# A change to a kernel

A Trainium2 kernel in raw Bass. Each change is traced through the code before it is run; then its result is given, and at the end why.

## The inputs

From the reference program:

~~~python
D_MODEL = 1024
BATCH = 1
SEQ = 256
DEPTH = 2
N_MIXERS = 2
N_META = 16
GRID_W = 64
NA_KH = 8
NA_KW = 16
NA_HEADS = 16
NA_HEAD_DIM = D_MODEL // NA_HEADS
DA_HEADS = 8
DA_HEAD_DIM = D_MODEL // (2 * DA_HEADS)
T5_BUCKETS = 32
T5_MAX_DIST = 128
Q_BLOCK = 128
D_FF = int(math.ceil(8 * D_MODEL / 3 / 128)) * 128
FFN_RES = 0.5
RMS_EPS = 1e-6
N_A_LAYERS = (DEPTH + 1) // 2
N_B_LAYERS = DEPTH // 2
DEPTH_2 = 1
MIX_WIDTH = D_MODEL
ATT_HEADS = 8
ATT_HEAD_DIM = 64
ATT_W = ATT_HEADS * ATT_HEAD_DIM
ROPE_DIM = ATT_HEAD_DIM // 4
ROPE_THETA = 500000.0
MOBA_BLOCK = 256
MOBA_TOPK = 3
Q_BLOCK_2 = 64
MLSTM_HEADS = 4
MLSTM_QK_DIM = 64
MLSTM_V_DIM = 128
ML_QK_W = MLSTM_HEADS * MLSTM_QK_DIM
ML_V_W = MLSTM_HEADS * MLSTM_V_DIM
MLSTM_CHUNK = 64
D_FF_2 = 4 * D_MODEL
EPS = 1e-6
IN_SPLITS = (ATT_W, ATT_W, ATT_W, ML_QK_W, ML_QK_W, ML_V_W, ML_V_W, MLSTM_HEADS, MLSTM_HEADS)
IN_WIDTH = 3 * ATT_W + 2 * ML_QK_W + 2 * ML_V_W + 2 * MLSTM_HEADS
_drawn_inputs = setup_inputs
def setup_inputs(seed=0):
    out = dict(first_inputs(seed))
    for name, value in second_inputs(seed + 1).items():
        if name != "x":
            out[name + "_2"] = value
    return out
def setup_inputs(seed=0):
    import zlib
    import numpy as np
    out = dict(_drawn_inputs(seed))
    spreads = {}
    factors = {'da_subln_g': 3.53,
     'g_mix_pre_2': 3.539,
     'b_igate_2': 64.0,
     'g_mlstm_out_2': 74.02,
     'g_mix_post_2': 16.738,
     'g_mlp_pre_2': 54.027,
     'g_mlp_post_2': 80.216}
    for name, (base, spread) in spreads.items():
        noise = np.random.default_rng([zlib.crc32(name.encode()), seed]).standard_normal(out[name].shape)
        drawn = base * np.exp(spread * noise) if base else spread * noise
        out[name] = __import__('jax').numpy.asarray(drawn.astype(out[name].dtype))
    for name, factor in factors.items():
        out[name] = (out[name] * factor).astype(out[name].dtype)
    return out
~~~

## The kernel

This version passes the check below. Parts that the changes do not touch are left out, as marked.

~~~python
import math
from contextlib import ExitStack
import numpy as np
import concourse.bass as bass
from concourse import mybir
ALU = mybir.AluOpType
ACT = mybir.ActivationFunctionType
AX_X = mybir.AxisListType.X
F32 = mybir.dt.float32
F32R = mybir.dt.float32r
I32 = mybir.dt.int32
P = 128
D = 1024
DC = D // P
NX = 256
NM = 16
NT = NX + NM
# ... lines 18 to 22 left out
GRID_W, GRID_H, NA_KH, NA_KW = 64, 4, 8, 16
# ... lines 24 to 29 left out
CW = PANEL_COLS
SLOTS = 4
FFN_PARTS = ((0, 6), (6, 5), (11, 6), (17, 5))
MLP_PARTS = ((0, 8), (8, 8), (16, 8), (24, 8))
FULL = 8
# ... lines 35 to 43 left out
G_COLS = 165
SUBS = [
# ... lines 46 to 49 left out
NA, DA, MIX, MLP = 1, 4, 6, 7
# ... lines 51 to 60 left out
SPLIT_IN, SPLIT_HEADS = split_counts()
class Phase:
    def __init__(self, panel, group, panels, groups):
        self.p0, self.a0, self.panels, self.groups = panel, group, panels, groups
# ... lines 65 to 78 left out
PHASES = phases()
# ... lines 80 to 88 left out
    ph = PHASES[phase_index]
# ... lines 90 to 93 left out
def program(nc, A, out):
    with ExitStack() as ctx:
        def sem(name):
            return ctx.enter_context(nc.semaphore(name))
        start = (nc.sbuf_base + 63) // 64 * 64
        cursor = [start]
        def sb(name, shape, dt=F32, at=None):
            cur = cursor if at is None else at
            t = nc.alloc_sbuf_tensor_at(name, shape, dt, offset=cur[0])
            cur[0] += (4 * int(np.prod(shape[1:])) + 63) // 64 * 64
            return t
        w_lo = sb("w_lo", [P, SLOTS, FULL * CW], F32R, [cursor[0]])
        raw = sb("raw", [P, SLOTS, FULL * CW])
        w_hi = sb("w_hi", [P, SLOTS, FULL * CW], F32R)
        h = sb("h", [P, DC, NT])
        x_hi_at = cursor[0]
        x_hi = sb("x_hi", [P, DC, NT], F32R)
        x_lo_at = cursor[0]
        x_lo = sb("x_lo", [P, DC, NT], F32R)
# ... lines 113 to 115 left out
        z_at = cursor[0] - 8 * NT * 4
# ... lines 117 to 120 left out
        sd = sb("sd", [P, NT])
        floor = sb("floor", [P, NT])
        gains = sb("gains", [P, G_COLS])
# ... lines 124 to 152 left out
        cosined = sb("cosined", [P, DC, NX], F32, c)
        c = [x_hi_at]
        ml_num = sb("ml_num", [P, 4, 2, P + 2], F32, c)
        c = [x_hi_at]
# ... lines 157 to 162 stand in the diff
        c = [region + 2 * (FF2 // P) * NX * 4]
        out_rows = sb("out_rows", [P, 2, D], F32, c)
        scaled_rows = sb("scaled_rows", [P, 2, D], F32, c)
        assert c[0] <= end
        c = [y_at]
        gain_wide = sb("gain_wide", [P, D], F32, c)
        assert c[0] <= z_at
# ... lines 170 to 242 left out
        aux = ctx.enter_context(nc.psum_tensor("aux", [P, 4, 512], F32))
# ... lines 244 to 249 left out
        raw_full = [sem(f"raw_full{i}") for i in range(SLOTS)]
        w_hi_ready = sem("w_hi_ready")
        w_lo_ready = sem("w_lo_ready")
        hi_piece = sem("hi_piece")
        lo_piece = sem("lo_piece")
        panel_used = sem("panel_used")
        acc_free = sem("acc_free")
        x_hi_ready = sem("x_hi_ready")
        x_ready = sem("x_ready")
        h_ready = sem("h_ready")
        half_done = sem("half_done")
        h_scaled = sem("h_scaled")
        sq_ready = sem("sq_ready")
        sq_added = sem("sq_added")
# ... lines 264 to 269 stand in the diff
        silu_ready = sem("silu_ready")
        hidf_ready = sem("hidf_ready")
# ... lines 272 to 358 left out
        def source(phase_index, i, j):
            k, second = divmod(phase_index, 2)
            k0, nk = parts_of(phase_index)[j]
            if k in (NA, DA, MIX):
                first = {NA: A["na_w_qkv"][0], DA: A["da_w_qkv"][0], MIX: A["w_in_2"][0]}[k]
# ... lines 364 to 409 left out
            return aux[:, (c + 2) % 4, 0:NX]
        def additions(event):
# ... lines 412 to 417 stand in the diff
            shared = True if n % 2 == 0 else n // 2 in SHARED_OUT
            if shared and isinstance(i, int) and (i, j) == (0, 2):
                return aux[:, 0:2, :]
            return acc[:, j % 2, :, :]
# ... lines 422 to 428 left out
        def _(sp):
            def load(phase_index, i, j):
# ... lines 431 to 434 left out
                wait(sp, panel_used, p - 3)
# ... lines 436 to 438 left out
            sp.dma_start(meta_rows[:, :], A["meta_tokens"]).then_inc(in_full, 16)
# ... lines 440 to 442 left out
            def tables_out():
                sp.wait_ge(bands_turned, 1)
                sp.dma_start(band_dram, bands[:, :]).then_inc(band_full, 16)
                sp.wait_ge(line_copied, 2)
                sp.dma_start(line_dram, line[:, :]).then_inc(line_full, 16)
            def diagonals_in(hd):
                for r in range(GRID_H):
                    t, part = divmod(r, 2)
# ... lines 451 to 454 left out
            def da_bias_in(hd):
                sp.dma_start(da_bias[:, hd, :, NM:NT],
                             bass.AP(line_dram.tensor, hd * reach, [[1, P], [P, 2], [1, NX]])).then_inc(da_bias_full, 16)
                sp.dma_start(da_bias[:, hd, :, 0:NM],
                             bass.AP(line_dram.tensor, hd * reach + NX, [[1, P], [P, 2], [1, NM]]))\
                    .then_inc(da_bias_full, 16)
            def value_blocks_in():
                sp.wait_ge(blocks_zeroed, 1)
                sp.wait_ge(mixers[NA]["vm_copied"], 1)
                for hd in range(16):
                    g, b = divmod(hd, 8)
                    sp.dma_start(v_blocks[NM * b:NM * b + NM, g, 64 * b:64 * b + 64], v_meta[0:NM, 64 * hd:64 * hd + 64])\
                        .then_inc(blocks_full, 16)
            def between(n, panel):
                if n == 1:
                    if panel < 8:
                        diagonals_in(panel + 8)
# ... lines 472 to 482 stand in the diff
                                     (tail[:, :, :], rows(A["w_in_2"][0])[:, :, 3072:3080])):
                        sp.dma_start(dst, src).then_inc(mix_full, 16)
            for n, ph in enumerate(PHASES):
# ... lines 486 to 492 stand in the diff
                    for j in range(8):
                        load(n, j // 4, j % 4)
                    for i in range(2, 5):
# ... lines 496 to 499 left out
                        if i == 2:
                            tables_out()
                            sp.wait_ge(band_full, 16)
                            for t in range(2):
                                sp.dma_start(na_bias[:, :, t, 0:NM],
                                             band_dram[:, BANDS - NM:BANDS].partition_broadcast(P)).then_inc(mask_full, 16)
                    first = 5
# ... lines 507 to 521 left out
            for t in range(2):
                for b in range(2):
                    sp.wait_ge(out_copied, 2 * t + b + 1)
                    sp.dma_start(out[0, P * t:P * t + P, 512 * b:512 * b + 512], out_rows[:, t, 512 * b:512 * b + 512])\
                        .then_inc(out_full, 16)
            sp.wait_ge(out_full, 64)
        @block.tensor
        def _(pe):
# ... lines 530 to 538 left out
            def panel(n, i, j, free, o, chunks, first, last, rhs_hi, rhs_lo, wait_rhs, halfway=None, at=4, inside=None):
                p = i * 4 + (PHASES[n].p0 + j)
                pe.wait_ge(w_lo_ready, p + 1)
                if free is not None:
                    wait(pe, acc_free, free)
# ... lines 544 to 552 left out
            def last_panel(k_, free, chunks, only, rhs_hi, rhs_lo):
                n = 2 * k_ + 1
                p = PHASES[n].p0 + PHASES[n].panels - 1
                tokens = rhs_hi.shape[2]
                pe.wait_ge(w_lo_ready, p + 1)
                if free is not None:
                    pe.wait_ge(acc_free, free)
                for m in range(2):
                    for q, k in enumerate(chunks):
                        w = slice(q * CW + m * P, q * CW + m * P + P)
                        mm = product(out_bank(k_, 1)[:, m, 0:tokens], w_hi[:, p % SLOTS, w], w_lo[:, p % SLOTS, w], rhs_hi[:, k, :],
                                     rhs_lo[:, k, :], only and q == 0, q == len(chunks) - 1)
                    mm.then_inc(panel_used if m else half_done, 1)
                sum_rest(k_, tokens)
# ... lines 567 to 577 stand in the diff
                            if k < 6:
                                pe.wait_ge(lo_piece, pieces_before(n // 2 - 1) + k // 2 + 1)
                            else:
                                pe.wait_ge(w_lo_ready, ph.p0 + 2)
                        if k == 0:
                            if not in_pieces:
                                pe.wait_ge(w_lo_ready, ph.p0 + j + 1)
                            pe.wait_ge(acc_free, ph.a0 - 1 + (1 if n == 2 * NA + 2 else j))
                            if n == 2 * DA + 1:
                                pe.wait_ge(mixers[DA]["evicted"], 14)
                        for m in range(2):
# ... lines 589 to 601 stand in the diff
                for part, xs, ready in ((w_hi, x_hi, x_hi_ready), (w_hi, x_lo, x_ready), (w_lo, x_hi, None)):
                    if part is w_lo:
                        pe.wait_ge(w_lo_ready, 1)
                    for k in range(DC):
                        if ready is not None:
                            pe.wait_ge(ready, k + 1)
                        if ready is x_hi_ready and k == 0:
                            keep_warm(aux[:, 3, :], 12)
                            pe.wait_ge(w_hi_ready, 1)
                        for m in range(2):
                            w = slice(k * CW + m * P, k * CW + m * P + P)
                            mm = nc.tensor.matmul(acc[:, 0, m, 0:NT], part[:, 0, w], xs[:, k, :],
                                                  start=ready is x_hi_ready and k == 0,
                                                  stop=part is w_lo and k == DC - 1)
                mm.then_inc(panel_used, 1)
            def table_lines():
                pe.wait_ge(tab_full, 32)
                pe.wait_ge(sd_ready, 1)
# ... lines 620 to 622 left out
            def fourth_panel(k_, tokens):
                ph = PHASES[2 * k_]
                slot = (ph.p0 + 3) % SLOTS
                pe.wait_ge(w_lo_ready, ph.p0 + 4)
                for m, bank in enumerate((aux[:, 3, :], acc[:, 1, 1, :])):
                    if m == 1:
                        pe.wait_ge(acc_free, ph.a0 + 2)
# ... lines 630 to 634 left out
            def ready_heads(k_):
                def ready(k):
                    pe.wait_ge(x_ready, SPLIT_HEADS[k_] + k + 1)
                return ready
            def from_x(k_, tokens, before_panel=None, inside=None, inside_third=None):
                n = 2 * k_
                ph = PHASES[n]
                def one(i, j, free, halfway=None, wait_rhs=lambda k: None, at=4, inside=None):
                    panel(n, i, j, free, banks(n, i, j), range(8), True, True, x_hi[:, :, 0:tokens], x_lo[:, :, 0:tokens],
                          wait_rhs, halfway, at, inside)
# ... lines 645 to 685 left out
            def from_na_heads():
# ... lines 687 to 691 left out
                for c in range(8):
# ... lines 693 to 695 left out
                    pe.wait_ge(x_ready, SPLIT_HEADS[NA] + c + 1)
# ... lines 697 to 739 left out
            def down_rows(units_before):
                ph = PHASES[2 * MLP + 1]
                for p in range(ph.panels):
                    slot = (ph.p0 + p) % SLOTS
                    last = p == ph.panels - 1
                    pe.wait_ge(w_lo_ready, ph.p0 + p + 1)
                    pe.wait_ge(hid_ready, units_before + p + 1)
                    if last:
                        pe.wait_ge(acc_free, ph.a0)
                        pe.wait_ge(h_scaled, 4 * MLP)
# ... lines 750 to 762 left out
            def sum_all(k_, tokens):
                pe.wait_ge(in_summed, k_ + 1)
                wait(pe, sd_ready, 2 * k_)
                wait(pe, floor_ready, k_)
                nc.tensor.matmul(ps_sum[:, 0:tokens], ones[:, :], sq_sum[:, 0, 0:tokens], start=True, stop=True)\
                    .then_inc(sum_ready, 1)
            def sum_rest(k_, tokens):
# ... lines 770 to 782 stand in the diff
            def turn_values(k, b):
                s = mixers[k]
# ... lines 785 to 790 left out
                for c in (2 * b, 2 * b + 1):
# ... lines 792 to 796 left out
                    else:
                        pe.wait_ge(acc_free, ph.a0 + place + 1)
                    if b == 3 and c % 2 == 0:
                        pe.wait_ge(sd_ready, 2 * k + 1)
# ... lines 801 to 812 left out
            def mix_queries_turn(q):
                if q == 4:
                    pe.wait_ge(mixers[MIX]["v_copied"], 2)
                    pe.wait_ge(acc_free, PHASES[2 * MIX].a0 + 9)
                    rotate_chunk(0, aux[:, 0, 0:NX])
                    rotate_chunk(1, aux[:, 1, 0:NX])
            def mix_keys_turn(q):
                if q == 4:
                    pe.wait_ge(rope_done, 2)
                    pe.wait_ge(acc_free, PHASES[2 * MIX].a0 + 11)
# ... lines 823 to 832 left out
            def mix_attention():
# ... lines 834 to 837 left out
                for step in range(n + 3):
# ... lines 839 to 846 left out
                    if step in (0, 3, 6, 9):
                        hd = step // 3
                        if hd == 0:
                            pe.wait_ge(acc_free, PHASES[2 * MIX].a0 + 11)
# ... lines 851 to 1166 left out
        def _(act):
            def high(n, i, j, piece=0, pieces=1):
                if isinstance(i, int):
                    n, local = next_panel(n, i * 4 + j)
                    i, j = divmod(local, 4)
                ph = PHASES[n]
                slot = (ph.p0 + j) % SLOTS
                size = parts_of(n)[j % 4][1] * CW // pieces
                w = slice(piece * size, piece * size + size)
                if piece == 0:
                    act.wait_ge(raw_full[slot], (i + ((ph.p0 + j) // 4 + 1)) * 16)
                ins = nc.scalar.activation(w_hi[:, slot, w], raw[:, slot, w], ACT.Copy)
                if piece == pieces - 1:
                    ins.then_inc(w_hi_ready, 1)
            def square(event, pair, src, tokens, bias=None):
                if pair == 0:
                    wait(act, sum_ready, event)
                    dst = sq_sum[:, :, 0:tokens]
                else:
                    if pair == 3:
                        act.wait_ge(sq_added, additions(event) + 1)
                    dst = sq[:, pair % 2, :, 0:tokens]
                if bias is None:
                    nc.scalar.activation(dst, src, ACT.Square).then_inc(sq_ready, 1)
                else:
                    nc.scalar.activation(dst[:, 0, :], src[:, 0, :], ACT.Square, bias=bias[0])
                    nc.scalar.activation(dst[:, 1, :], src[:, 1, :], ACT.Square, bias=bias[1]).then_inc(sq_ready, 1)
            def square_half(k, m):
                tokens = SUBS[k][4]
                if m == 1:
                    ph = PHASES[2 * k + 1]
                    act.wait_ge(panel_used, ph.p0 + ph.panels)
# ... lines 1199 to 1208 left out
            def deviation(k, tokens):
                act.wait_ge(sum_ready, 2 * k + 2)
                act.wait_ge(rstd_ready, 2 * k + 1)
                nc.scalar.activation(sd[:, 0:tokens], ps_post[:, 0:tokens], ACT.Sqrt, bias=eps[:, 0:1], scale=1.0 / D)\
                    .then_inc(sd_ready, 1)
                if k < MLP:
                    nc.scalar.activation(floor[:, 0:tokens], ps_post[:, 0:tokens], ACT.Identity, bias=eps[:, 1:2],
                                         scale=EPS / D).then_inc(floor_ready, 1)
            def deviation_in(k, tokens):
                if k == 0:
                    act.wait_ge(sum_ready, 1)
                    nc.scalar.activation(floor[:, 0:tokens], ps_sum[:, 0:tokens], ACT.Sqrt, bias=eps[:, 0:1], scale=1.0 / D)\
                        .then_inc(sd_ready, 1)
                else:
                    act.wait_ge(variance_ready, k)
# ... lines 1224 to 1230 stand in the diff
                tokens = SUBS[0][3]
                for c in range(DC):
                    high_part(0, c)
# ... lines 1234 to 1236 left out
                for pair in range(4):
                    square(0, pair, h[:, 2 * pair:2 * pair + 2, 0:tokens], tokens)
            def high_piece(n, piece):
                ph = PHASES[n]
                slot = (ph.p0 + 1) % SLOTS
                size = FULL * CW // 4
                w = slice(piece * size, piece * size + size)
                if piece == 0:
                    act.wait_ge(raw_full[slot], ((ph.p0 + 1) // 4 + 1) * 16)
                nc.scalar.activation(w_hi[:, slot, w], raw[:, slot, w], ACT.Copy)\
                    .then_inc(hi_piece if piece < 3 else w_hi_ready, 1)
            def boundary(k):
                tokens = SUBS[k][4]
                n = 2 * k + 2
                in_pieces = k not in (NA, DA, MIX)
                square_half(k, 0)
                if in_pieces:
# ... lines 1254 to 1256 left out
                if in_pieces:
                    high_piece(n, 2)
# ... lines 1259 to 1269 stand in the diff
                    load_table(ACT.Silu)
            def bodies(n, step):
# ... lines 1272 to 1285 left out
            def output_steps(n, k):
# ... lines 1287 to 1289 left out
                def step(i, j):
                    local = 4 * i + j
                    if local == 1:
                        load_table(ACT.Sqrt)
                    if (local + 1) % groups_of == 0 and local < last and k < MLP:
                        g = local // groups_of
                        act.wait_ge(panel_used, PHASES[n].p0 + local + 1)
# ... lines 1297 to 1468 left out
            for k in range(8):
# ... lines 1470 to 1472 left out
                if k in (NA, DA, MIX):
# ... lines 1474 to 1504 left out
                    if k == NA:
# ... lines 1506 to 1511 left out
                        for c in range(8):
# ... lines 1513 to 1515 left out
                            nc.scalar.activation(x_hi[:, c, :], na_banks[c][:, 0:NT], ACT.Copy).then_inc(x_hi_ready, 1)
# ... lines 1517 to 1520 left out
                    if k == MIX:
                        mix_attention()
                        for q, c in enumerate(mix_heads):
# ... lines 1524 to 1529 left out
                            nc.scalar.activation(x_hi[:, c, 0:NX], src, ACT.Copy).then_inc(x_hi_ready, 1)
# ... lines 1531 to 1549 left out
                else:
                    before = ffns.index(k) * FC // 2
                    def step(i, j):
                        split(n, i, j)
                        a, u, unit = i * 4 + (ph.a0 + j), j // 2, i * 2 + (before + j // 2)
                        if j % 2 == 0:
                            act.wait_ge(acc_free, a + 1)
# ... lines 1557 to 1576 left out
        def _(dve):
            def low(n, i, j):
                if isinstance(i, int):
                    n, local = next_panel(n, i * 4 + j)
                    i, j = divmod(local, 4)
                ph = PHASES[n]
                slot = (ph.p0 + j) % SLOTS
                w = slice(0, parts_of(n)[j % 4][1] * CW)
                dve.wait_ge(w_hi_ready, i * 4 + (ph.p0 + j + 1))
                nc.vector.tensor_tensor(w_lo[:, slot, w], raw[:, slot, w], w_hi[:, slot, w].bitcast(F32), ALU.subtract)\
                    .then_inc(w_lo_ready, 1)
            def reciprocal(k, tokens):
                dve.wait_ge(sd_ready, 2 * k + 1)
                nc.vector.reciprocal(rstd[:, 0, 0:tokens], floor[:, 0:tokens]).then_inc(rstd_ready, 1)
# ... lines 1591 to 1597 stand in the diff
            def add_squares(event, pair, tokens):
                dve.wait_ge(sq_ready, squares_before(event) + pair + 1)
                wait(dve, sq_added, additions(event) + pair - 1)
                nc.vector.tensor_tensor(sq_sum[:, :, 0:tokens], sq_sum[:, :, 0:tokens], sq[:, pair % 2, :, 0:tokens],
                                        ALU.add).then_inc(sq_added, 1)
            def add_halves(k, tokens):
                dve.wait_ge(sq_added, additions(2 * k) + 3)
                nc.vector.tensor_tensor(sq_sum[:, 0, 0:tokens], sq_sum[:, 0, 0:tokens], sq_sum[:, 1, 0:tokens],
                                        ALU.add).then_inc(in_summed, 1)
            def scaled_y(k, c, src, tokens):
                g1 = SUBS[k][1] + c
                if k == NA:
                    return nc.vector.tensor_scalar(y[:, c, 0:tokens], src, gains[:, G_NA_BO + c:G_NA_BO + c + 1],
                                                   gains[:, g1:g1 + 1], ALU.add, ALU.mult)
                return nc.vector.tensor_scalar(y[:, c, 0:tokens], src, gains[:, g1:g1 + 1], None, ALU.mult)
            def scale_h(k, c0, c1):
                tokens = SUBS[k][4]
                s = sd[:, 0:tokens].unsqueeze(1).broadcast_to([P, c1 - c0, tokens])
# ... lines 1616 to 1622 stand in the diff
                ph = PHASES[n]
                slot = (ph.p0 + 1) % SLOTS
                size = FULL * CW // 4
                w = slice(piece * size, piece * size + size)
                if piece < 3:
                    dve.wait_ge(hi_piece, pieces_before(n // 2 - 1) + piece + 1)
                else:
                    dve.wait_ge(w_hi_ready, ph.p0 + 2)
                nc.vector.tensor_tensor(w_lo[:, slot, w], raw[:, slot, w], w_hi[:, slot, w].bitcast(F32), ALU.subtract)\
                    .then_inc(lo_piece if piece < 3 else w_lo_ready, 1)
            def post_sum(k):
                tokens = SUBS[k][4]
                dve.wait_ge(sq_ready, squares_before(2 * k + 1) + 4)
# ... lines 1636 to 1641 stand in the diff
                if in_pieces:
                    post_sum(k)
                for m in range(2):
                    dve.wait_ge(sq_ready, squares_before(2 * k + 1) + 4 + m)
                    ins = scaled_y(k, 6 + m, out_bank(k, 1)[:, m, 0:tokens], tokens)
                    if in_pieces and m == 0:
                        low_piece(2 * k + 2, 0)
# ... lines 1649 to 1675 stand in the diff
                add_halves(k + 1, SUBS[k + 1][3])
                low(2 * k + 2, 0, 3)
            def variance(k, tokens):
                dve.wait_ge(sum_ready, 2 * k + 1)
                dve.wait_ge(floor_ready, k)
                nc.vector.scalar_tensor_tensor(out=floor[:, 0:tokens], in0=ps_sum[:, 0:tokens], scalar=1.0 / D,
                                               in1=floor[:, 0:tokens], op0=ALU.mult, op1=ALU.add).then_inc(variance_ready, 1)
            def unscale_h(k, part):
                tokens = SUBS[k][3]
                if part == 0:
                    nc.vector.reciprocal(rstd[:, 1, 0:tokens], sd[:, 0:tokens]).then_inc(rstd_ready, 1)
                    return
                if part == 1:
                    dve.wait_ge(rstd_ready, 2 * k + 1)
                    dve.wait_ge(x_ready, SPLIT_IN[k] + 8)
# ... lines 1691 to 1717 left out
            def evacuate(n, i, j, tokens, dst, p, factor=None):
                dve.wait_ge(panel_used, p + 1)
                if n > 0 and isinstance(i, int) and (i, j) == (0, 3):
                    nc.vector.tensor_tensor(dst[:, 0, :], aux[:, 3, 0:tokens], rstd[:, 0, 0:tokens], ALU.mult)
                    nc.vector.tensor_tensor(dst[:, 1, :], acc[:, 1, 1, 0:tokens], rstd[:, 0, 0:tokens], ALU.mult)\
                        .then_inc(acc_free, 1)
# ... lines 1724 to 1730 left out
                ins.then_inc(acc_free, 1)
# ... lines 1732 to 1748 left out
            def output_steps(n, k):
                ph = PHASES[n]
                tokens = SUBS[k][4]
                groups_of = ph.panels // ph.groups
                last = ph.panels - 1
                def step(i, j):
                    local = 4 * i + j
                    if (local + 1) % groups_of == 0 and local < last and k < MLP:
                        g = local // groups_of
                        dve.wait_ge(sq_ready, squares_before(2 * k + 1) + g + 1)
                        if g == 2 and k in (NA, DA, MIX):
                            add_squares(2 * k + 1, 2, tokens)
                            dve.wait_ge(sq_added, additions(2 * k + 1) + 2)
                            nc.vector.tensor_tensor(sq_sum[:, 0, 0:tokens], sq_sum[:, 0, 0:tokens], sq_sum[:, 1, 0:tokens],
                                                    ALU.add).then_inc(sq_added, 1)
# ... lines 1764 to 1769 stand in the diff
                        low(n, i, j + 3)
                    if local == last - 1 and k in (NA, DA, MIX):
                        post_sum(k)
                        low(n, i, j + 3)
                    if k == 0 and local in (4, 6, 9, 11):
                        mask_bias((4, 6, 9, 11).index(local))
                    if k > 0 and k not in (NA, DA, MIX) and 4 <= local < 9:
                        unscale_h(k, local - 4)
                    if local == last and k < MLP:
                        residual(k)
                bodies(n, step)
            def mask_bias(g):
                dve.wait_ge(bias_full[g], 16 * 16)
                dve.wait_ge(mask_full, 16 * 3)
                for hd in range(4 * g, 4 * g + 4):
                    b = na_bias[:, hd, :, NM:NT].rearrange("p t (y x) -> p t y x", y=4)
                    nc.vector.tensor_tensor(b, b, na_mask[:, :].unsqueeze(1).unsqueeze(1).broadcast_to([P, 2, 4, GRID_W]),
                                            ALU.add).then_inc(masked, 2)
# ... lines 1788 to 1875 left out
            def low_half(half):
                n, local = next_panel(2 * MIX, 13)
# ... lines 1878 to 1999 left out
            def mix_part(i, j):
                if (i, j) == (0, 2):
# ... lines 2002 to 2012 left out
                    c1 = 6.28125
# ... lines 2014 to 2112 left out
            for k in range(8):
# ... lines 2114 to 2299 left out
                else:
                    before = ffns.index(k) * FC // 2
                    def step(i, j):
# ... lines 2303 to 2308 left out
                        if j % 2:
                            dve.wait_ge(silu_ready, unit + 1)
                            dve.wait_ge(acc_free, a + 1)
# ... lines 2312 to 2315 left out
                            nc.vector.tensor_tensor(hid_lo[:, dst, 0:tokens], up, hid_hi[:, dst, 0:tokens].bitcast(F32),
                                                    ALU.subtract).then_inc(hid_ready, 1)
# ... lines 2318 to 2322 left out
            for t in range(2):
                for b in range(2):
                    q = 2 * t + b
                    half = slice(512 * b, 512 * b + 512)
                    if b == 1:
                        nc.vector.tensor_scalar(stat[:, 1, t:t + 1], stat[:, 0, 2 * t:2 * t + 1], 1.0 / D, EPS,
                                                ALU.mult, ALU.add).then_inc(row_bias, 1)
# ... lines 2330 to 2337 left out
                for b in range(2):
                    half = slice(512 * b, 512 * b + 512)
                    nc.vector.scalar_tensor_tensor(out=out_rows[:, t, half], in0=scaled_rows[:, t, half],
                                                   scalar=stat[:, 3, t:t + 1], in1=acc_flat[:, 2 * t + b, :],
                                                   op0=ALU.mult, op1=ALU.add).then_inc(out_copied, 1)
        @block.gpsimd
        def _(pool):
            def add_squares(event, tokens, alone):
                for pair in range(1, 3 if alone else 2):
                    pool.wait_ge(sq_ready, squares_before(event) + pair + 1)
                    wait(pool, sq_added, additions(event) + pair - 1)
                    nc.gpsimd.tensor_tensor(sq_sum[:, :, 0:tokens], sq_sum[:, :, 0:tokens],
                                            sq[:, pair % 2, :, 0:tokens], ALU.add).then_inc(sq_added, 1)
                if not alone:
                    return
# ... lines 2353 to 2358 stand in the diff
                    nc.gpsimd.memset(v_blocks[:, :, :], 0.0).then_inc(blocks_zeroed, 1)
                if k == NA:
# ... lines 2361 to 2377 left out
                if k == MIX:
# ... lines 2379 to 2385 left out
                    nc.gpsimd.tensor_tensor(tail_lo[:, :, 0:4], tail[:, :, 0:4], tail_hi[:, :, 0:4].bitcast(F32), ALU.subtract)
                    nc.gpsimd.tensor_tensor(tail_lo[:, :, 32:36], tail[:, :, 4:8], tail_hi[:, :, 32:36].bitcast(F32),
                                            ALU.subtract).then_inc(tail_step, 1)
                    pool.wait_ge(rope_sin, 2)
                    for c in cos_order:
                        if c in (0, 4):
                            pool.wait_ge(acc_free, PHASES[2 * k].a0 + (9 if c == 0 else 11))
                        if c == 2:
                            pool.wait_ge(panel_used, PHASES[2 * k].p0 + 12)
                        if c == 6:
                            pool.wait_ge(acc_free, PHASES[2 * k].a0 + 12)
                        dst = cos_first[:, c // 4 * 2 + c % 4, :] if c % 4 < 2 else cosined[:, c, :]
# ... lines 2398 to 2403 stand in the diff
    nf = np.maximum(n, 1).astype(np.float32)
    large = 8 + (np.log(nf / np.float32(8)) / np.float32(math.log(16)) * np.float32(8)).astype(np.int32)
    large = np.minimum(large, 15)
    return np.where(rel > 0, 16, 0) + np.where(n < 8, n, large)
def shape_constants():
# ... lines 2409 to 2411 left out
    first = np.clip(col - NA_KW // 2, 0, GRID_W - NA_KW)
    inside = (col[None, :] >= first[:, None]) & (col[None, :] < first[:, None] + NA_KW)
# ... lines 2414 to 2437 left out
def kernel(**inputs):
# ... lines 2439 to 2444 left out
    A = {name: nc.dram_tensor(f"in_{name}", a.shape, mybir.dt.from_np(a.dtype), kind="ExternalInput").ap()
# ... lines 2446 to 2450 left out
~~~

## The check

Each version is built for the chip and then run in the instruction-level simulator with its race detector on. The run must end, and the outputs must be finite and agree with the reference within bounds. A version can fail by a data race, a semaphore race, a deadlock, NaN or inf, wrong values, a read of memory that it has not written, or a refusal by the build. The simulator fills memory that was never written with NaN and refuses most reads of bytes that still belong to an earlier tile.

## Change 1, to the kernel above

~~~diff
--- before.py
+++ after.py
@@ -157,6 +157,13 @@
         na_probs = sb("na_probs", [P, 16, NT], F32, c)
         c = [sq_at]
         gathered = sb("gathered", [P, 2, 2, P], F32, c)
+        c = [z_at]
+        h_gained = sb("h_gained", [P, NT], F32, c)
+        y_hi = sb("y_hi", [P, NT], F32R, c)
+        y_lo = sb("y_lo", [P, NT], F32R, c)
+        part_hi = sb("part_hi", [P, NT], F32R, c)
+        part_lo = sb("part_lo", [P, NT], F32R, c)
+        assert c[0] <= z_at + 8 * NT * 4
         c = [z_at + 2 * NT * 4]
         da_probs = sb("da_probs", [P, 4, NT], F32, c)
         assert c[0] <= z_at + 8 * NT * 4
@@ -264,6 +271,9 @@
         in_summed = sem("in_summed")
         post_summed = sem("post_summed")
         sum_ready = sem("sum_ready")
+        y_split = sem("y_split")
+        part_ready = sem("part_ready")
+        first_done = sem("first_done")
         sd_ready = sem("sd_ready")
         rstd_ready = sem("rstd_ready")
         scaled_ready = sem("scaled_ready")
@@ -412,6 +422,8 @@
             return 3 * event
         def squares_before(event):
             return 9 * (event // 2) + 4 * (event % 2)
+        def h_before(k):
+            return DC + (DC - 1) * (k - 1)
         def pieces_before(k):
             return 3 * [0, 2, 3, 5].index(k)
         def banks(n, i, j):
@@ -472,11 +484,11 @@
                 if n == 5:
                     if panel == 0:
                         sp.wait_ge(line_full, 16)
-                        sp.wait_ge(h_ready, DC * (NA + 2))
+                        sp.wait_ge(h_ready, h_before(NA + 2))
                     if panel < 8:
                         da_bias_in(panel)
                 if n == 11 and panel == 0:
-                    sp.wait_ge(h_ready, DC * (DA + 2))
+                    sp.wait_ge(h_ready, h_before(DA + 2))
                     for dst, src in ((causal[:, :], A["causal"]), (causal_t[:, :], A["causal_t"]),
                                      (rotate[:, :], A["rotate"]), (pick[:, :], A["pick"]), (freq[:, :], A["freq"]),
                                      (pos_i[:, :], A["positions_2"][0].partition_broadcast(P)),
@@ -486,7 +498,8 @@
                 bodies = ph.panels // 4
                 first = 0
                 if n == 2 * MLP + 1:
-                    sp.wait_ge(h_ready, DC * (MIX + 2))
+                    sp.wait_ge(h_ready, h_before(MIX + 2))
+                    sp.wait_ge(first_done, 2 * MIX + 2)
                     sp.dma_start(gain_wide[:, :], A["vectors"][G_MLP_POST - 96:G_MLP_POST - 96 + DC, :]
                                  .rearrange("c p -> (c p)").partition_broadcast(P)).then_inc(gain_full, 16)
                 if n == 0:
@@ -567,11 +580,43 @@
             def first_panels(k_, tokens):
                 n = 2 * k_
                 ph = PHASES[n]
-                for k in range(DC):
-                    shared_chunk(n, SPLIT_IN[k_], tokens, k)
+                pe.wait_ge(part_ready, 2 * k_ - 1)
+                shared_high(n, tokens, 0, part_hi[:, 0:tokens], False)
+                pe.wait_ge(x_hi_ready, SPLIT_IN[k_] + 1)
+                shared_high(n, tokens, 1, x_hi[:, 1, 0:tokens], False)
+                pe.wait_ge(part_ready, 2 * k_)
+                shared_low(n, tokens, 0, part_lo[:, 0:tokens])
+                pe.wait_ge(x_ready, SPLIT_IN[k_] + 1)
+                shared_low(n, tokens, 1, x_lo[:, 1, 0:tokens])
+                for k in range(2, DC):
+                    shared_chunk(n, SPLIT_IN[k_] - 1, tokens, k)
+                pe.wait_ge(x_ready, SPLIT_IN[k_] + 8)
+            def first_y(k_, tokens, products):
+                n = 2 * k_ + 2
+                ph = PHASES[n]
+                for at in products:
+                    j, m, part, ys = ([(j, m, *kind) for j in range(2) for m in range(2)
+                                       for kind in ((w_hi, y_hi), (w_lo, y_hi), (w_hi, y_lo))])[at]
+                    if at == 0:
+                        pe.wait_ge(w_lo_ready, ph.p0 + 1)
+                        pe.wait_ge(acc_free, ph.a0 - 1)
+                        pe.wait_ge(y_split, 2 * k_ + 2)
+                    if at == (3 if k_ == NA else 6):
+                        pe.wait_ge(acc_free, ph.a0)
+                    if at == 6:
+                        if k_ in (NA, DA, MIX):
+                            pe.wait_ge(w_lo_ready, ph.p0 + 2)
+                        else:
+                            pe.wait_ge(lo_piece, pieces_before(k_) + 1)
+                    nc.tensor.matmul(banks(n, 0, j)[:, m, 0:tokens], part[:, (ph.p0 + j) % SLOTS, m * P:m * P + P],
+                                     ys[:, 0:tokens], start=at % 3 == 0, stop=False)
             def shared_chunk(n, base, tokens, k):
+                    pe.wait_ge(x_hi_ready, base + k + 1)
+                    shared_high(n, tokens, k, x_hi[:, k, 0:tokens], k == 0)
+                    pe.wait_ge(x_ready, base + k + 1)
+                    shared_low(n, tokens, k, x_lo[:, k, 0:tokens])
+            def shared_high(n, tokens, k, xs, first):
                     ph = PHASES[n]
-                    pe.wait_ge(x_hi_ready, base + k + 1)
                     for j in range(2):
                         in_pieces = n % 2 == 0 and j == 1 and n // 2 - 1 not in (NA, DA, MIX)
                         if in_pieces and k % 2 == 0:
@@ -589,13 +634,14 @@
                             w = slice(k * CW + m * P, k * CW + m * P + P)
                             for part in (w_hi, w_lo):
                                 nc.tensor.matmul(banks(n, 0, j)[:, m, 0:tokens], part[:, (ph.p0 + j) % SLOTS, w],
-                                                 x_hi[:, k, 0:tokens], start=k == 0 and part is w_hi, stop=False)
-                    pe.wait_ge(x_ready, base + k + 1)
+                                                 xs, start=first and part is w_hi, stop=False)
+            def shared_low(n, tokens, k, xs):
+                    ph = PHASES[n]
                     for j in range(2):
                         for m in range(2):
                             w = slice(k * CW + m * P, k * CW + m * P + P)
                             mm = nc.tensor.matmul(banks(n, 0, j)[:, m, 0:tokens], w_hi[:, (ph.p0 + j) % SLOTS, w],
-                                                  x_lo[:, k, 0:tokens], start=False, stop=k == DC - 1)
+                                                  xs, start=False, stop=k == DC - 1)
                         if k == DC - 1:
                             mm.then_inc(panel_used, 1)
             def opening_panel():
@@ -770,13 +816,13 @@
                 pe.wait_ge(post_summed, k_ + 1)
                 pe.wait_ge(sd_ready, 2 * k_ + 1)
                 nc.tensor.matmul(ps_post[:, 0:tokens], ones[:, :], sq_sum[:, 0, 0:tokens], start=True, stop=False)
+                first_y(k_, tokens, range(2))
                 if k_ in SHARED_OUT:
                     pe.wait_ge(acc_free, PHASES[2 * k_ + 1].a0 + 3)
                 pe.wait_ge(sq_ready, squares_before(2 * k_ + 1) + 5)
                 nc.tensor.matmul(ps_post[:, 0:tokens], ones[:, :], sq[:, 1, 1, 0:tokens], start=False, stop=True)\
                     .then_inc(sum_ready, 1)
-                if k_ < MLP:
-                    keep_warm(aux[:, 0, :], 8)
+                first_y(k_, tokens, range(2, 12))
             def keep_warm(bank, count):
                 for _ in range(count):
                     nc.tensor.matmul(bank[:, 0:P], ones[:, :], ones[:, :], start=True, stop=True)
@@ -1224,7 +1270,7 @@
                     nc.scalar.activation(floor[:, 0:tokens], floor[:, 0:tokens], ACT.Sqrt).then_inc(sd_ready, 1)
             def high_part(k, c):
                 g0, _, _, tokens, _ = SUBS[k]
-                act.wait_ge(h_ready, DC * k + c + 1)
+                act.wait_ge(h_ready, c + 1 if k == 0 else h_before(k) + (c or DC - 1))
                 nc.scalar.activation(x_hi[:, c, 0:tokens], h[:, c, 0:tokens], ACT.Copy,
                                      scale=gains[:, g0 + c:g0 + c + 1]).then_inc(x_hi_ready, 1)
             def split_first():
@@ -1259,11 +1305,18 @@
                 deviation(k, tokens)
                 if in_pieces:
                     high_piece(n, 3)
-                for c in range(DC):
-                    high_part(k + 1, c)
-                    if c % 2:
-                        high(n, 0, 2, c // 2, 4)
-                        square(n, c // 2, h[:, c - 1:c + 1, 0:tokens], tokens)
+                for pair in range(4):
+                    for c in (2 * pair, 2 * pair + 1):
+                        if c > 0:
+                            high_part(k + 1, c)
+                    high(n, 0, 2, pair, 4)
+                    if pair == 1:
+                        act.wait_ge(first_done, 2 * k + 2)
+                        square(n, 0, h[:, 0:2, 0:tokens], tokens)
+                    if pair == 3:
+                        high_part(k + 1, 0)
+                    if pair > 0:
+                        square(n, pair, h[:, 2 * pair:2 * pair + 2, 0:tokens], tokens)
                 high(n, 0, 3)
                 deviation_in(k + 1, tokens)
                 if k + 1 not in (NA, DA, MIX, MLP):
@@ -1591,7 +1644,7 @@
                 dve.wait_ge(rstd_ready, max(2 * k, 1))
             def low_part(k, c):
                 g0, _, _, tokens, _ = SUBS[k]
-                dve.wait_ge(x_hi_ready, SPLIT_IN[k] + c + 1)
+                dve.wait_ge(x_hi_ready, SPLIT_IN[k] + (c + 1 if k == 0 else (c - 1) % DC + 1))
                 nc.vector.scalar_tensor_tensor(
                     out=x_lo[:, c, 0:tokens], in0=h[:, c, 0:tokens], scalar=gains[:, g0 + c:g0 + c + 1],
                     in1=x_hi[:, c, 0:tokens].bitcast(F32), op0=ALU.mult, op1=ALU.subtract).then_inc(x_ready, 1)
@@ -1616,7 +1669,7 @@
                 nc.vector.tensor_tensor(h[:, c0:c1, 0:tokens], h[:, c0:c1, 0:tokens], s, ALU.mult).then_inc(scaled_ready, c1 - c0)
             def add_y(k, c0, c1):
                 tokens = SUBS[k][4]
-                dve.wait_ge(scaled_ready, DC * k + c1)
+                dve.wait_ge(scaled_ready, (DC - 1) * k + c1 - 1)
                 nc.vector.tensor_tensor(h[:, c0:c1, 0:tokens], h[:, c0:c1, 0:tokens], y[:, c0:c1, 0:tokens], ALU.add)\
                     .then_inc(h_ready, c1 - c0)
             def low_piece(n, piece):
@@ -1636,6 +1689,23 @@
                 dve.wait_ge(sq_added, additions(2 * k + 1) + 3)
                 nc.vector.tensor_tensor(sq_sum[:, 0, 0:tokens], sq_sum[:, 0, 0:tokens], sq[:, 1, 0, 0:tokens],
                                         ALU.add).then_inc(post_summed, 1)
+            def y_parts(k):
+                tokens = SUBS[k][4]
+                gain = gains[:, SUBS[k + 1][0]:SUBS[k + 1][0] + 1]
+                dve.wait_ge(acc_free, PHASES[2 * k + 1].a0 + 1)
+                nc.vector.tensor_scalar(h_gained[:, 0:tokens], h[:, 0, 0:tokens], gain, None, ALU.mult)
+                nc.vector.tensor_scalar(y_hi[:, 0:tokens], y[:, 0, 0:tokens], gain, None, ALU.mult).then_inc(y_split, 1)
+                dve.wait_ge(y_split, 2 * k + 1)
+                nc.vector.scalar_tensor_tensor(out=y_lo[:, 0:tokens], in0=y[:, 0, 0:tokens], scalar=gain,
+                                               in1=y_hi[:, 0:tokens].bitcast(F32), op0=ALU.mult, op1=ALU.subtract)\
+                    .then_inc(y_split, 1)
+            def part_low(k, tokens):
+                gain = gains[:, SUBS[k + 1][0]:SUBS[k + 1][0] + 1]
+                dve.wait_ge(part_ready, 2 * k + 1)
+                dve.wait_ge(first_done, 2 * k + 1)
+                nc.vector.scalar_tensor_tensor(out=part_lo[:, 0:tokens], in0=h[:, 0, 0:tokens], scalar=gain,
+                                               in1=part_hi[:, 0:tokens].bitcast(F32), op0=ALU.mult, op1=ALU.subtract)\
+                    .then_inc(part_ready, 1)
             def residual(k):
                 tokens = SUBS[k][4]
                 in_pieces = k not in (NA, DA, MIX)
@@ -1649,27 +1719,25 @@
                         low_piece(2 * k + 2, 1)
                 ins.then_inc(acc_free, 1)
                 dve.wait_ge(sd_ready, 2 * k + 2)
-                scale_h(k, 0, 1)
-                add_y(k, 0, 1)
+                nc.vector.tensor_tensor(part_hi[:, 0:tokens], h_gained[:, 0:tokens], sd[:, 0:tokens], ALU.mult)\
+                    .then_inc(part_ready, 1)
                 scale_h(k, 1, 2)
                 add_y(k, 1, 2)
-                if k < MLP:
-                    low_part(k + 1, 0)
                 for q in range(1, 4):
                     scale_h(k, 2 * q, 2 * q + 2)
-                    if k < MLP and q > 1:
+                    if q > 1:
                         low_part(k + 1, 2 * q - 2)
                     if q == 3:
                         dve.wait_ge(acc_free, PHASES[2 * k + 1].a0 + 4)
                     add_y(k, 2 * q, 2 * q + 2)
-                    if in_pieces and q < 3:
-                        low_piece(2 * k + 2, q + 1)
-                    if k < MLP:
-                        low_part(k + 1, 2 * q - 1)
-                if k == MLP:
-                    return
+                    if q == 1:
+                        part_low(k, tokens)
+                    elif in_pieces:
+                        low_piece(2 * k + 2, q)
+                    low_part(k + 1, 2 * q - 1)
                 low_part(k + 1, 6)
                 low_part(k + 1, 7)
+                low_part(k + 1, 0)
                 low(2 * k + 2, 0, 2)
                 for pair in range(1, 4):
                     add_squares(2 * k + 2, pair, SUBS[k + 1][3])
@@ -1764,6 +1832,8 @@
                         for m in range(2):
                             ins = scaled_y(k, 2 * g + m, (banks(n, 0, g) if k in SHARED_OUT else out_bank(k, g))[:, m, 0:tokens], tokens)
                         ins.then_inc(acc_free, 1)
+                    if local == (1 if k in (NA, DA, MIX) else 12) and k < MLP:
+                        y_parts(k)
                     if local <= last - 2 and (k not in SHARED_OUT or local > 0):
                         low(n, i, j + 2)
                     if local == last - 2 and k < MLP:
@@ -2353,6 +2423,13 @@
                 pool.wait_ge(sq_added, additions(event) + 2)
                 nc.gpsimd.tensor_tensor(sq_sum[:, 0, 0:tokens], sq_sum[:, 0, 0:tokens], sq_sum[:, 1, 0:tokens],
                                         ALU.add).then_inc(sq_added, 1)
+            def first_residual(k, tokens):
+                pool.wait_ge(sd_ready, 2 * k + 2)
+                nc.gpsimd.tensor_tensor(h[:, 0, 0:tokens], h[:, 0, 0:tokens], sd[:, 0:tokens], ALU.mult)\
+                    .then_inc(first_done, 1)
+                pool.wait_ge(part_ready, 2 * k + 2)
+                nc.gpsimd.tensor_tensor(h[:, 0, 0:tokens], h[:, 0, 0:tokens], y[:, 0, 0:tokens], ALU.add)\
+                    .then_inc(first_done, 1)
             for k in range(8):
                 if k == NA:
                     pool.wait_ge(sum_ready, 2)
@@ -2398,6 +2475,7 @@
                         nc.gpsimd.tensor_tensor(dst, proj[:, c, 0:NX], cosine[:, :], ALU.mult).then_inc(rope_cos, 1)
                 if k < MLP:
                     add_squares(2 * k + 1, SUBS[k][4], k not in (NA, DA, MIX))
+                    first_residual(k, SUBS[k][4])
 def t5_buckets():
     rel = np.arange(-(NT - 1), NX)
     n = np.abs(rel)
~~~

### Trace

1. Hunks in order.
- Five [P, NT] tensors at `z_at`, overlapping `da_probs`.
- Semaphores `y_split`, `part_ready`, `first_done`, and helper `h_before`.
- SP waits renumbered; the `gain_wide` load gains a `first_done` wait.
- PE: `first_panels` is rewritten, `first_y` is new, `shared_chunk` is split, and `sum_rest` replaces warm-up by `first_y`.
- ACT: `high_part` counts and `boundary` order.
- DVE: `low_part`, `add_y`, `y_parts`, `part_low`, `residual`, and a call at local 1 or 12.
- Pool: `first_residual`.

2. Space. Five tensors of 272*4 = 1088 bytes (a multiple of 64) make 5440, under the asserted 8704. No new SBUF is taken.

3. `h_ready`. Residual k now adds 1 + 2 + 2 + 2 = 7, after an initial 8. `h_before(1)` = 8, `h_before(2)` = 15, `h_before(8)` = 57. In boundary 0, `high_part(1, 1)` waits 9, which `add_y(0, 1, 2)` gives; chunk 7 waits 15. Chunk 0 also waits 15, but Pool writes it. Is that covered? ACT runs `act.wait_ge(first_done, 2 * k + 2)` at pair 1 and chunk 0 at pair 3, so yes. `scaled_ready` also steps by 7: `add_y(k, 1, 2)` waits 7k+1, `add_y(k, 6, 8)` waits 7k+7. These agree.

4. Split order. ACT makes chunks 1, 2, ..., 7, 0. `low_part` waits `(c - 1) % DC + 1`: 1 for chunk 1, 7 for chunk 7, 8 for chunk 0. DVE issues 1; 2, 3; 4, 5; 6, 7, 0, so `x_ready` has the same order. `first_panels` waits +1 for chunk 1, and base `SPLIT_IN - 1` gives +k for k = 2 to 7. Later panels read chunk 0 only after the closing `x_ready` +8 wait. Sub 0 keeps c+1.

5. Arithmetic. Chunk 0's input is gain*(h*sd + y). `first_y` adds y_hi with w_hi and w_lo, and y_lo with w_hi. `first_panels` adds the same three products for part_hi and part_lo. `part_low` subtracts part_hi from gain*(h*sd), so it also recovers the rounding of the other multiplication order. Weight columns `m * P:m * P + P` equal the k = 0 slice. Nothing is counted twice, since `first_panels` skips x chunk 0.

6. PSUM flags. Products 0, 3, 6, 9 start the four (j, m) banks; every later one has `first=False`. Each is a 512-fp32 bank, and the Trainium skill's page on PSUM says `first_mm` clears only the bank it writes. The interleaved `ps_post` group therefore matters only if it shares one of these banks; its placement is left out, and the old kernel already had it beside panels 0 and 1.

7. Does the earlier start meet a reader of acc? Product 0 waits `acc_free` a0-1. DVE gives that after its group 2 copy, itself behind `sq_ready`, so ACT's read is over too. Bank j = 1 waits a0, given by residual's chunk-7 copy after both half squares. For NA the old code demanded a0 already for j = 0; now product 0 goes at a0-1 and product 3, bank acc[0,1], at a0. That requires `out_bank(NA, 1)` to leave acc[0,0] alone; its definition is not printed. No printed line shows a conflict.

8. PE waits in `first_y`. `w_lo_ready` p0+1 comes from step `last - 2`, p0+2 for mixers from `last - 1`; otherwise `lo_piece` +1 comes inside residual before a0. `y_split` 2k+2 comes at local 1 or 12. None needs a later PE instruction.

9. `y_parts` operands. For FFN, group size 4 puts y chunk 0 at local 3, unscaling at locals 4 to 8, and this call at 12. Is the wait on a0+1 too old to cover the unscaled h? DVE's local-11 `sq_ready` wait follows ACT's `panel_used`, hence PE's `w_lo_ready` for that panel, whose `low` was issued at local 9, after the unscaling. That orders it. For mixers the unscaling lines are left out. `y_hi` to `y_lo` is held by `y_split` 2k+1. `h_gained` to `part_hi` passes through `sd_ready`, which needs PE's sum and so `y_split` 2k+2.

10. Pool and DVE on h chunk 0. Pool waits `sd_ready` 2k+2, hence after `y_parts` read h. It scales, giving `first_done` 2k+1. DVE's `part_low` waits that and reads; Pool adds y only at `part_ready` 2k+2, which also puts its own first write behind a semaphore, as the Trainium skill's GPSIMD page asks across Q7 cores. All operands are SBUF, so Pool may take them.

11. Is there a cycle in the boundary? ACT's pair-1 wait needs Pool, which needs DVE's q = 1 `part_low`; DVE until then needs `sd_ready` 2k+2 and Pool's `first_done` 2k+1, and x_hi chunk 1 only for the later `low_part`, given at pair 0. DVE's `low_part(k + 1, 0)` needs ACT's `high_part(k + 1, 0)`, placed before square 3, which waits for DVE's first addition. Weight piece 3 of `high` also precedes it. `low_piece` order becomes 0, 1, 2 at q = 2, 3 at q = 3, and the counters match. The chain ends.

12. Reuse of z and y. `da_probs` covers 2NT to 6NT of z; `y_parts(DA)` follows output panel 0, which consumed all heads. PE reads `part_lo` before panel 0 finishes, so attention writes come later. Other users of z lie in omitted lines. `gain_wide` overlays y, which Pool now reads; `first_done` 2*MIX+2 = 14 covers it. `square` pair 0 reads h chunk 0 after the same wait. Other counters have one incrementing engine each.

13. Removed lines: the MLP branches of `residual` go, and the call is `if local == last and k < MLP`; the `keep_warm` call had no reader.

14. Weighing: no fault is found in printed lines. The riskiest access is Pool's read-modify-write of h chunk 0 beside DVE and ACT, closed by `pool.wait_ge(part_ready, 2 * k + 2)` and `act.wait_ge(first_done, 2 * k + 2)`. What remains is the unseen NA bank layout and users of z. The forecast is a pass; a data race would be the likeliest failure.

Verdict before the run: it passes the check (chance of passing: 80 in 100).

### Result

The version passed the check. It also gave the right result on a Trainium2 chip.

## Why change 1 passed

A near version failed with a data race:

~~~text
RaceCondition: Single-core race (core 0)
READ(y_55) without proper synchronization with prior op WRITE(y_55) which is DVE instruction #325, but this READ is only synchronized with DVE instructions through #324.
Prior Instruction I-11915 : DVE TensorScalarPtr wait:S[sq_ready]>=14 out=[dt.float32@y_55_set:[[2176, 128], [1, 272]]] in=[dt.float32@acc_set:[[2048, 128], [1, 272]], dt.float32@gains_62_set+120:[[165, 128], [1, 1]], dt.float32@gains_62_set+24:[[165, 128], [1, 1]]] op0=AluOpType.add reverse0=False op1=AluOpType.mult reverse1=False apply_transpose=False is_tensor_scalar_addr=False is_scalar_tensor_tensor=False is_tensor_tensor_scan=False negate_second_output=False 
[cut]
~~~

From that version to this one:

~~~diff
--- before.py
+++ after.py
@@ -1693,4 +1693,5 @@
                 tokens = SUBS[k][4]
                 gain = gains[:, SUBS[k + 1][0]:SUBS[k + 1][0] + 1]
+                dve.wait_ge(acc_free, PHASES[2 * k + 1].a0 + 1)
                 nc.vector.tensor_scalar(h_gained[:, 0:tokens], h[:, 0, 0:tokens], gain, None, ALU.mult)
                 nc.vector.tensor_scalar(y_hi[:, 0:tokens], y[:, 0, 0:tokens], gain, None, ALU.mult).then_inc(y_split, 1)
~~~

The easiest place to break is the read of `y` chunk 0 in `y_parts`, a DVE read of what DVE itself wrote. For NA, `y_parts` runs at local 1. Chunk 0 was written at local 0 by `scaled_y`, and only the chunk 1 copy after it increments `acc_free`. Local 1's `sq_ready` wait concerns group 1's squares and does not prove that the chunk 0 write has landed.

The line `dve.wait_ge(acc_free, PHASES[2 * k + 1].a0 + 1)` does: that count is reached by the local 0 copy pair. The near version differs only by lacking it. Its message names I-11915, which waits `sq_ready` >= 14. `squares_before(3)` + 0 + 1 is 9 + 4 + 1 = 14, so k = 1 (NA) and group 0. Its output starts `y` at chunk 0, and the unsynchronised READ is of `y_55`. The message does not print the reader; it is likely the `y_hi` instruction.

The deciding rule comes from the message and a skill page: DVE order alone does not make a same-engine read-after-write safe. The Trainium skill's VectorE page says so, and also that one intervening DVE op removed the staleness measured there, so harm on the chip from the near version is unclear and not run. The full version was right on the chip.

The trace in hindsight. No single step decided it; the pass rests on steps 3, 4, 8, 10 and 11, whose counts recompute. Step 9 cited the wait on a0+1 only for h ("too old to cover the unscaled h?") and never closed the `y` chunk 0 read, which that line protects in the mixers.

Step 12: "Other counters have one incrementing engine each" is false. `sq_added` is incremented by DVE and Pool; it holds of the new `y_split`, `part_ready` and `first_done`.

Step 6's remark that the old kernel already had `ps_post` beside panels 0 and 1 gives no support. There the products of those panels waited for `x_hi` chunks that ACT makes after `deviation`, which itself waits for the closed sum, so the two groups were not open together.

Steps 6, 7, 9 and 12 left points on omitted lines: placement of `ps_post`, `out_bank(NA, 1)`, mixer unscaling and other users of z. The pass settles these for the checker; the chip result shows right values there.

To carry over. When a change adds a DVE instruction reading what an earlier DVE instruction wrote, find the semaphore wait that covers that write for each operand separately, and for each call site, since a later loop position may be covered by another chain while an early one is not.
